# A change to a kernel

A Trainium2 kernel in raw Bass. Each change is traced through the code before it is run; then its result is given, and at the end why.

## The inputs

From the reference program:

~~~python
D_MODEL = 1024
BATCH = 1
SEQ = 512
DEPTH = 1
HEAD_DIM = 64
N_FOX_HEADS = 8
N_SB_HEADS = 8
FOX_WIDTH = N_FOX_HEADS * HEAD_DIM
SB_WIDTH = N_SB_HEADS * HEAD_DIM
MIX_WIDTH = FOX_WIDTH + SB_WIDTH
IN_COLS = 3 * FOX_WIDTH + 3 * SB_WIDTH + N_FOX_HEADS
Q_BLOCK = 128
N_MEM = 256
N_MEM_HEADS = 4
MEM_HEAD_DIM = D_MODEL // N_MEM_HEADS
D_FF = ((8 * D_MODEL // 3 + 255) // 256) * 256
CONV_WIDTH = 3
EPS = 1e-6
DEPTH_2 = 2
CHUNK = 64
N_A = DEPTH_2 // 2
N_B = DEPTH_2 - N_A
GMLP_BLOCK = 128
GATE_DIM = 2 * D_MODEL
A_GROUPS = 8
A_GROUP_DIM = GATE_DIM // A_GROUPS
B_HEADS = 8
QK_NOPE = 128
QK_ROPE = 64
V_HEAD = 128
Q_LORA = 384
KV_LORA = 256
ROPE_THETA = 10000.0
D_FF_2 = 4 * D_MODEL
_drawn_inputs = setup_inputs
def setup_inputs(seed=0):
    out = dict(first_inputs(seed))
    for name, value in second_inputs(seed + 1).items():
        if name != "x":
            out[name + "_2"] = value
    return out
def setup_inputs(seed=0):
    import zlib
    import numpy as np
    out = dict(_drawn_inputs(seed))
    spreads = {}
    factors = {'fox_out_g': 4.748,
     'sb_out_g': 4.637,
     'xattn_norm_g': 8.0,
     'mem_norm_g': 8.0,
     'ffn_norm_g': 4.35,
     'conv_b': 4.477,
     'a_ln_v_g_2': 4.817,
     'a_ln_v_b_2': 8.0,
     'b_q_norm_g_2': 8.0,
     'kv_src_norm_g_2': 4.44,
     'kv_a_norm_g_2': 3.653}
    for name, (base, spread) in spreads.items():
        noise = np.random.default_rng([zlib.crc32(name.encode()), seed]).standard_normal(out[name].shape)
        drawn = base * np.exp(spread * noise) if base else spread * noise
        out[name] = __import__('jax').numpy.asarray(drawn.astype(out[name].dtype))
    for name, factor in factors.items():
        out[name] = (out[name] * factor).astype(out[name].dtype)
    return out
~~~

## The kernel

This version passes the check below. Parts that the changes do not touch are left out, as marked.

~~~python
from contextlib import ExitStack
import numpy as np
import concourse.bass as bass
from concourse import mybir
F32 = mybir.dt.float32
F32R = mybir.dt.float32r
I32 = mybir.dt.int32
ALU = mybir.AluOpType
ACT = mybir.ActivationFunctionType
AX = mybir.AxisListType
P = 128
S = 512
D = 1024
KT = D // P
TT = S // P
NMEM = 256
MT = NMEM // P
HEADS = 8
HD = 64
# ... lines 20 to 30 left out
SLOT = 2048
COLS = 256
PIECES = 2
# ... lines 34 to 50 left out
def weight_stream(w):
    def columns(name, first, n=COLS, tiles=2):
        v = w[name].rearrange("(k p) n -> p k n", p=P)
        def parts(raw):
            return [(raw.rearrange("p (k n) -> p k n", n=COLS)[:, :, 0:n], v[:, :, first:first + n])]
        return SLOT, tiles, parts, max(n, P)
    def rows(name, granule):
# ... lines 58 to 61 left out
    def quarter(name, granule, half, tiles=4):
# ... lines 63 to 66 left out
    def tokens(name, block):
        return [quarter(name, 0, block, tiles=1), quarter(name, 1, block, tiles=3)]
# ... lines 69 to 83 left out
    def kv_heads(c):
        v = w["kv_w_b_2"].rearrange("(k p) n -> p k n", p=P)
        return SLOT, 8, lambda raw: [(raw.rearrange("p (k n) -> p k n", k=2), v[:, :, 1024 * c:1024 * c + 1024])], 0
    def mlp(up, down):
        u = lambda g: columns(up, COLS * g)
        return [x for n in range(8) for x in (u(2 * n), u(2 * n + 1), quarter(down, n, 0), quarter(down, n, 1))]
    g = lambda n: columns("w_up", COLS * n)
    v = lambda n: columns("w_up", D_FF + COLS * n)
# ... lines 92 to 99 stand in the diff
    for n in range(5):
        out += [g(2 * n + 1), v(2 * n + 1), g(2 * n + 2), v(2 * n + 2)] + down("w_down", n)
    out += [rows("w_down", 10)]
    gate_u = [columns("a_w_in_2", COLS * c) for c in range(8)]
    for n in range(4):
        out += [("tiles", 2)] * (n == 3) + tokens("a_w_in_2", GATE // 512 + n)
    out += [("tiles", 2)]
    out += gate_u[0:7] + [("tiles", 4)] + gate_u[7:8]
    for n in range(4):
        first, second = down("a_w_out_2", n)
        out += [first, ("tiles", 4 if n < 3 else 0), second]
    not_shared = sum(item[0] != "tiles" for item in out)
# ... lines 112 to 114 left out
    out += [x for p in range(4) for x in (q_heads(p), ("tiles", 1))] + [kv_heads(c) for c in range(2)]
# ... lines 116 to 118 left out
def build(nc, w, out):
    x_in, mem_in = w["x"], w["mem"]
    freq = nc.inline_tensor(np.tile((np.float32(10000.0) ** (-np.arange(0, ROPE, 2, dtype=np.float32)
                                    / np.float32(ROPE))).astype(np.float32), 4).reshape(P, 1), name="inv_freq")
    with ExitStack() as ctx:
        def sb(name, shape, dt=F32):
            return ctx.enter_context(nc.sbuf_tensor(name, shape, dt))
        def sem(name):
            return ctx.enter_context(nc.semaphore(name))
        raw = sb("raw", [P, 2, SLOT])
        w_hi = sb("w_hi", [P, 2, SLOT], F32R)
        w_lo = sb("w_lo", [P, 2, SLOT], F32R)
        x = sb("resid", [P, KT, S])
        h_hi = sb("h_hi", [P, KT, S], F32R)
# ... lines 133 to 136 left out
        ident = sb("ident", [P, P])
# ... lines 138 to 140 left out
        rstd = sb("rstd", [P, 2, S])
        rstd_col = sb("rstd_col", [P, 12])
# ... lines 143 to 151 left out
        x_stage, mem_stage = at(0, TT, D), at(14336, MT, D)
        vec_stage = at(12288, 3, P)
        mem_t = at(19456, KT, NMEM)
        sq_mem, sq_x = at(16384, KT, NMEM), at(8192, KT, S)
# ... lines 156 to 164 left out
        f_z, f_a = at(12800, S), at(13312, S)
# ... lines 166 to 176 left out
        OUT_PIECES = [(half, t) for half in range(2) for t in range(TT)]
        neg_max, row_sum, row_inv = small[:, 0:2], small[:, 2:4], small[:, 4:6]
        eps_t, invf, phase = small[:, 6:7], small[:, 7:8], small[:, 8:9]
        one_col, b_forget = small[:, 9:10], small[:, 10:11]
        mix0_gain = small[:, 24:32]
        ln_mv, ln_std = small[:, 12:20].rearrange("p (t s) -> p t s", s=2), small[:, 20:24]
        bias_of = [biases[:, j:j + 1, :] for j in range(4)]
# ... lines 184 to 193 stand in the diff
        consts = sem("consts")
        masks_ready = sem("masks_ready")
        w_loaded = [sem("w_loaded0"), sem("w_loaded1")]
        w_hi_done = sem("w_hi_done")
        w_split = sem("w_split")
        w_split_pool = sem("w_split_pool")
        tile_full = sem("tile_full")
        tile_taken = sem("tile_taken")
        vec_t = sem("vec_t")
        hi_done = sem("hi_done")
        h_ready = sem("h_ready")
        g_ready = sem("g_ready")
        sq_done = sem("sq_done")
# ... lines 207 to 209 left out
        own = sem("own")
        act_own = sem("act_own")
        act_out = sem("act_out")
# ... lines 213 to 221 left out
        c_ready = sem("c_ready")
# ... lines 223 to 235 left out
        def quarter_view(t, slot):
            return t[:, slot, :].rearrange("p (k n) -> p k n", k=4)
        def gain(name, i=0):
            c = COLUMN[name] + i
            return vec[:, c:c + 1]
# ... lines 241 to 254 left out
        GROUP = {"fox": HEADS, "sb": HEADS, "mem": 2, "mla": TT}
        def keys(kind, i):
            return NMEM if kind == "mem" else P * (i + 1)
        CHUNKS, ENDS, LOADS = [], [], []
        passed, loads = 0, [0, 0]
        stream, NOT_SHARED = weight_stream(w)
# ... lines 261 to 267 stand in the diff
        SHARED = [c >= NOT_SHARED for c in range(len(CHUNKS))]
        def by_vector(chunks):
            return PIECES * chunks - sum(SHARED[:chunks])
        def by_pool(chunks):
            return sum(SHARED[:chunks])
        def split_piece(c, j):
            size, _, _, used = CHUNKS[c]
            at = slice(j * size // PIECES, (j + 1) * size // PIECES)
            views = [t[:, c % 2, at] for t in (w_hi, w_lo, raw)]
            if 0 < used < COLS:
                views = [t.rearrange("p (k n) -> p k n", n=COLS)[:, :, 0:used] for t in views]
            return views
        block = ctx.enter_context(nc.Block())
        @block.sync
# ... lines 282 to 291 stand in the diff
                    sp.wait_ge(w_split, by_vector(c - 1))
                    if SHARED[c - 2]:
                        sp.wait_ge(w_split_pool, by_pool(c - 1))
                for dst, src in parts(raw[:, c % 2, :]):
                    sp.dma_start(dst, src).then_inc(w_loaded[c % 2], 16)
            for k in range(4):
                half, t = OUT_PIECES[2 * k]
                sp.wait_ge(out_vector, k + 1)
                sp.wait_ge(out_scalar, k + 1)
                cut = slice(512 * half, 512 * half + 512)
                sp.dma_start(out.rearrange("(t p) n -> p t n", p=P)[:, t:t + 2, cut], out_stage[:, t:t + 2, cut])\
                  .then_inc(stored, 16)
            sp.wait_ge(stored, 16 * 4)
        @block.gpsimd
        def _(pool):
# ... lines 307 to 320 left out
            G.tensor_copy(masks[:, 0, :], ident[:]).then_inc(masks_ready, 1)
# ... lines 322 to 324 left out
            pool.wait_ge(masks_ready, 2)
            G.affine_select(out=masks[:, STRICT, :], in_=biases[:, 1, :], compare_op=ALU.is_gt, fill=MASKED, base=0,
                            pattern=[[-1, P]], channel_multiplier=1).then_inc(masks_ready, 1)
# ... lines 328 to 334 stand in the diff
                pool.dma_start(fox_k[HD:HD + 1, h, :], f_z[h:h + 1, :]).then_inc(c_loaded, 16)
            pool.wait_ge(s_full, len(BLOCKS))
            of_pair = fox_q.rearrange("p (a j) n -> p j a n", j=2)
            G.memset(of_pair[HD:P, 0, :, :], 0.0).then_inc(q_filled, 1)
            G.memset(of_pair[0:HD, 1, :, :], 0.0).then_inc(q_filled, 1)
            for c in range(NOT_SHARED, len(CHUNKS)):
                hi, lo, src = split_piece(c, 1)
                pool.wait_ge(w_hi_done, PIECES * c + 2)
                G.tensor_tensor(lo, src, hi.bitcast(F32), ALU.subtract).then_inc(w_split_pool, 1)
        @block.tensor
        def _(pe):
            chunk, tile, h_n, g_n, stats = Count(), Count(), Count(), Count(), Count()
            unit, group = Count(), Count()
            def wait_chunk():
                pe.wait_ge(w_split, by_vector(chunk.n + 1))
                if SHARED[chunk.n]:
                    pe.wait_ge(w_split_pool, by_pool(chunk.n + 1))
            def next_bank():
                if tile.n >= 4:
                    pe.wait_ge(tile_taken, tile.n - 3)
                return tile_bank[tile.n % 4]
            def full(last):
                last.then_inc(tile_full, 1)
                tile.n += 1
            def split_sum(dst, stationary, moving, arrive=None, part=None):
                n = len(stationary)
                for k in part or range(n):
                    (a_hi, a_lo), (b_hi, b_lo) = stationary[k], moving[k]
                    if arrive is not None:
                        pe.wait_ge(h_ready, arrive + k + 1)
                    nc.tensor.matmul(dst, a_hi, b_hi, start=(k == 0), stop=False)
                    nc.tensor.matmul(dst, a_hi, b_lo, start=False, stop=False)
                    last = nc.tensor.matmul(dst, a_lo, b_hi, start=False, stop=(k == n - 1))
                return last
            def h_tiles(n=KT, first=0, cut=slice(0, S)):
                return [(h_hi[:, first + k, cut], h_lo[:, first + k, cut]) for k in range(n)]
            def mem_tiles(cut=slice(0, NMEM)):
                views = [t[:].rearrange("p a b -> p (a b)").rearrange("p (k n) -> p k n", n=NMEM) for t in (g_hi, g_lo)]
                return [(views[0][:, k, cut], views[1][:, k, cut]) for k in range(KT)]
# ... lines 374 to 386 stand in the diff
                if half == 0 and ks[0] == 0:
                    pe.wait_ge(tile_taken, first + t - 3)
                for k in ks:
                    if arrive is not None and t == 0:
                        pe.wait_ge(h_ready, arrive + 4 * half + k + 1)
                    (a_hi, a_lo), = h_tiles(1, 4 * half + k, slice(P * t, P * t + P))
# ... lines 393 to 401 left out
            def by_token(arrive=None, between=lambda: None):
                first = tile.n
                for half in range(2):
                    for t in range(TT):
                        token_part(first, half, t, range(4), arrive)
                    if half == 0:
                        between()
            def back(granule, tiles=range(KT), in_h=False):
                p = granule % 2
                if tiles[0] == 0:
                    wait_chunk()
                    if in_h:
                        pe.wait_ge(h_ready, h_n.n + 2)
# ... lines 415 to 418 left out
                moving = h_tiles(2, 2 * granule) if in_h else \
# ... lines 420 to 425 left out
            def down():
                moving = [(g_hi[:, k, :], g_lo[:, k, :]) for k in range(4)]
                wait_chunk()
                first = tile.n
                for k in range(4):
                    pe.wait_ge(g_ready, g_n.n + k + 1)
                    for n in range(4):
                        if k == 0:
                            pe.wait_ge(tile_taken, first + n - 3)
                        last = split_sum(tile_bank[(first + n) % 4][:], w_tiles(4, slice(P * n, P * n + P), quarter_view),
                                         moving, part=range(k, k + 1))
# ... lines 437 to 445 left out
            def stat(acc, tokens=S, by_col=False, bank=stat_bank, col_at=0):
                pe.wait_ge(acc_ready, stats.n + 1)
                if group.n:
                    pe.wait_ge(o_taken, group.n)
                if stats.n:
                    pe.wait_ge(std_done, stats.n)
                if bank is not None:
                    last = nc.tensor.matmul(bank[:, 0:tokens], ones[:], acc, start=True, stop=True)
                for t in range(tokens // P if by_col else 0):
                    last = nc.tensor.matmul(col_bank[:, col_at + t:col_at + t + 1], acc[:, P * t:P * t + P], ones[:, 0:1],
# ... lines 456 to 469 stand in the diff
                first, first_group = unit.n, group.n
                v_end = tile.n
                for s in range(n + 3):
                    if s < n:
                        u = first + s
                        if s == 0 or late(s - 1) != late(s):
                            pe.wait_ge(tile_taken, v_end - v_tiles - late(s))
# ... lines 477 to 479 left out
                        scores(h, i, s_bank[u % 2][:, 0:keys(kind, i)]).then_inc(s_full, 1)
                    if 0 <= s - 3 < n:
# ... lines 482 to 484 left out
                        if s == 3 and v_tiles:
                            pe.wait_ge(tile_taken, v_end)
# ... lines 487 to 506 left out
            def several(ops):
                for j, (dst, a, b, first, last) in enumerate(ops):
                    ins = nc.tensor.matmul(dst, a, b, start=first, stop=last)
                return ins
            pe.wait_ge(consts, CONSTANTS)
            pe.wait_ge(vec_loaded, 16)
            for g, rows in enumerate(VECTORS):
# ... lines 514 to 520 stand in the diff
                    wait_chunk()
                dst = next_bank()[:, 0:NMEM] if quarter == 0 else tile_bank[tile.n % 4][:, 0:NMEM]
                last = split_sum(dst, w_tiles(KT, slice(P * j, P * j + P)), mem_tiles(),
                                 part=range(2 * quarter, 2 * quarter + 2))
                if quarter == 3:
                    full(last)
# ... lines 527 to 545 left out
            def fox_scores(h, i, dst):
                return several([(dst, fox_q[0:HD + 1, h, P * i:P * i + P], fox_k[0:HD + 1, h, 0:P * (i + 1)], True, False),
                                hide(dst, i, CAUSAL)])
            def sb_scores(h, i, dst):
                return several([(dst, fox_q[:, h, P * i:P * i + P], sb_k[:, h // 2, 0:P * (i + 1)], True, False),
                                hide(dst, i, STRICT)])
# ... lines 552 to 567 stand in the diff
            pe.wait_ge(q_filled, 1)
            pe.wait_ge(masks_ready, 4)
            values_first = tile.n + KT
# ... lines 571 to 593 left out
            def of_fox(half, piece):
                n, ks = piece // 2, range(2 * (piece % 2), 2 * (piece % 2) + 2)
                if piece == 0:
                    wait_chunk()
                    pe.wait_ge(tile_taken, fox_end)
# ... lines 599 to 612 left out
            moving = [(g_hi[:, k, :], g_lo[:, k, :]) for k in range(4)]
            wait_chunk()
            first = tile.n
            for k in range(4):
                pe.wait_ge(tile_taken, sb_end - 3 + k)
                for n in range(4):
                    if k == 0:
                        pe.wait_ge(tile_taken, first + n - 3)
                    last = split_sum(tile_bank[(first + n) % 4][:], w_tiles(4, slice(P * n, P * n + P), quarter_view),
                                     moving, part=range(k, k + 1))
# ... lines 623 to 685 left out
            def out_half(n, half):
                wait_chunk()
                for c in range(4):
                    dst = next_bank()
                    for k in range(4):
                        if half == 0 and c == 0:
                            pe.wait_ge(g_ready, g_n.n + k + 1)
                        last = split_sum(dst[:], w_tiles(4, slice(P * c, P * c + P), quarter_view),
                                         [(GATED_HI[n][:, q, :], GATED_LO[n][:, q, :]) for q in range(4)],
                                         part=range(k, k + 1))
# ... lines 696 to 732 left out
            pe.wait_ge(h_ready, h_n.n + 3)
# ... lines 734 to 746 left out
            pe.wait_ge(h_ready, h_n.n + 2)
# ... lines 748 to 774 left out
            for q, (half, t) in enumerate(OUT_PIECES):
                if t == 0:
                    pe.wait_ge(y_ready, 4 * half + 4)
                if q < 4:
                    pe.wait_ge(tile_taken, tile.n - 3 + q)
# ... lines 780 to 788 left out
        def _(dve):
            V = nc.vector
            tile, hi_n, g_n, mine, stats, acts, made = (Count() for _ in range(7))
            sq_n, unit, group = Count(), Count(), Count()
            def keep_order(ins):
                ins.then_inc(own, 1)
                mine.n += 1
            def settle():
                dve.wait_ge(own, mine.n)
            low_n = Count()
            def split_low(pieces=PIECES):
                for _ in range(pieces):
                    if low_n.n < PIECES * len(CHUNKS):
                        c, j = low_n.n // PIECES, low_n.n % PIECES
                        low_n.n += 1
                        if j == 0 or not SHARED[c]:
                            hi, lo, src = split_piece(c, j)
                            dve.wait_ge(w_hi_done, PIECES * c + j + 1)
                            V.tensor_tensor(lo, src, hi.bitcast(F32), ALU.subtract).then_inc(w_split, 1)
            def take(fn):
                dve.wait_ge(tile_full, tile.n + 1)
                b = tile_bank[tile.n % 4]
                fn(b).then_inc(tile_taken, 1)
                tile.n += 1
            def low_half(lo, hi, src, scale, ready):
                dve.wait_ge(hi_done, hi_n.n + 1)
                hi_n.n += 1
                if scale is None:
                    V.tensor_tensor(lo, src, hi.bitcast(F32), ALU.subtract).then_inc(ready, 1)
                else:
                    V.scalar_tensor_tensor(lo, src, scale, hi.bitcast(F32), ALU.mult, ALU.subtract).then_inc(ready, 1)
            def lo_h(n, name):
                g = mix0_gain[:, n:n + 1] if name == "final, mix0" else gain(name, n)
                low_half(h_lo[:, n, :], h_hi[:, n, :], x[:, n, :], g, h_ready)
            def lo_g(granule, j, src):
                p = 2 * (granule % 2) + j
                low_half(g_lo[:, p, :], g_hi[:, p, :], src, None, g_ready)
                g_n.n += 1
# ... lines 827 to 835 stand in the diff
                    ins = V.tensor_tensor(s[:, 0:m, :], s[:, 0:m, :], s[:, n - m:n, :], ALU.add)
                    n -= m
                    if n > 1:
                        keep_order(ins)
                        settle()
                ins.then_inc(acc_ready, 1)
# ... lines 842 to 877 left out
            def attention(kind, units, out_group, between):
                n, per = len(units), GROUP[kind]
                first = unit.n
                for s in range(n + 4):
                    if 0 <= s - 2 < n:
# ... lines 883 to 889 left out
                        elif kind == "sb":
# ... lines 891 to 896 left out
                            V.tensor_tensor(prob[:, u % 2, 0:nk], prob[:, u % 2, 0:nk],
                                            stick[:, S - nk + 1:S + 1], ALU.mult).then_inc(p_ready, 1)
# ... lines 899 to 911 left out
                    if 0 <= s - 3 < n and (s - 3) % per == per - 1:
                        dve.wait_ge(pv_done, first + s - 3 + 1)
                        out_group((s - 3) // per, o_bank)
                        group.n += 1
                    if kind in ("fox", "sb"):
                        between(s)
                unit.n += n
# ... lines 919 to 931 stand in the diff
            def mem_values_of(c):
                def two_tokens(b):
                    for t in range(MT):
                        last = V.tensor_scalar(mem_v[:, t, COLS * c:COLS * c + COLS], b[:, COLS * t:COLS * t + COLS],
# ... lines 936 to 942 stand in the diff
                            r = slice(HD * j, HD * j + HD)
                            last = V.scalar_tensor_tensor(fox_q[rows(r), 2 * n + j, :], b[r, :], HD ** -0.5,
# ... lines 945 to 953 stand in the diff
                            r = slice(HD * j, HD * j + HD)
# ... lines 955 to 962 stand in the diff
                    if n % 2:
                        each_chunk(n // 2)
# ... lines 965 to 994 stand in the diff
                    split_low()
            def mixed_group(kind):
# ... lines 997 to 1008 left out
            def normed():
                acts.n += 1
                dve.wait_ge(act_out, acts.n)
# ... lines 1012 to 1022 left out
            def beside_fox(s):
# ... lines 1024 to 1026 left out
                for t in range(TT):
                    if s == SB_VALUES_AT[8 + 2 * t + 1] + 1:
                        head_values(sb_v, t)
                if s in FOX_PIECES:
                    split_low(1)
# ... lines 1032 to 1038 stand in the diff
            def beside_sb(s):
                if 1 <= s < 3:
                    take_mixed(h_hi, h_lo, "fox_out_g", 2 * s - 2)
                    take_mixed(h_hi, h_lo, "fox_out_g", 2 * s - 1)
# ... lines 1043 to 1094 left out
            def gated(pair):
                def w_col(name, j):
                    return gain(name, 2 * pair + (j % 2) + 22 * (j // 2))
                for j in range(4):
                    acts.n += 1
                    dve.wait_ge(act_out, acts.n)
                    keep_order(V.scalar_tensor_tensor(conv_y[:, j, :], conv_u[:, j, 1:S + 1], w_col("conv_w1", j),
                                                      conv_y[:, j, :], ALU.mult, ALU.add))
                for j in range(4):
                    dve.wait_ge(own, mine.n - 3 + j)
                    V.scalar_tensor_tensor(conv_y[:, j, :], conv_u[:, j, 0:S], w_col("conv_w0", j),
                                           conv_y[:, j, :], ALU.mult, ALU.add).then_inc(t_made, 1)
# ... lines 1107 to 1109 left out
                for j in range(2):
                    acts.n += 1
                    dve.wait_ge(act_out, acts.n)
# ... lines 1113 to 1139 left out
            for both, a, m in pairs:
                ins = V.tensor_tensor(both, both, a, ALU.mult)
# ... lines 1142 to 1157 left out
            dve.wait_ge(tile_taken, tile.n)
# ... lines 1159 to 1163 left out
            dve.wait_ge(act_out, acts.n)
# ... lines 1165 to 1313 left out
            def add_squares(n):
                dve.wait_ge(sq_done, sq_n.n + n + 1)
                settle()
                ins = V.tensor_tensor(sq[:, 0, :], sq[:, 0, :], sq[:, n, :], ALU.add)
# ... lines 1318 to 1341 left out
            dve.wait_ge(act_out, acts.n)
            def rotated(n, others=lambda: None):
# ... lines 1344 to 1348 left out
                dve.wait_ge(tile_taken, tile.n)
# ... lines 1350 to 1398 left out
            V.reciprocal(rstd_col[:, 0:4], rstd_col[:, 0:4]).then_inc(t_made, 1)
            made.n += 1
            dve.wait_ge(t_made, made.n)
            for q in range(0, len(OUT_PIECES), 2):
                half, t = OUT_PIECES[q]
                dve.wait_ge(out_full, q + 1)
                V.tensor_scalar(out_stage[:, t, 512 * half:512 * half + 512], out_banks(tile.n)[q][:],
                                rstd_col[:, t:t + 1], None, ALU.mult).then_inc(out_vector, 1)
        @block.scalar
        def _(act):
# ... lines 1409 to 1414 stand in the diff
            high_n = Count()
            def split_high(pieces=PIECES):
                for _ in range(pieces):
# ... lines 1418 to 1424 stand in the diff
                        A(hi, src, ACT.Copy).then_inc(w_hi_done, 1)
                        high_n.n += 1
            def beside(steps):
                return lambda s: split_high(1) if s + 1 in steps else None
            def taken(n=1):
                tile.n += n
                act.wait_ge(tile_taken, tile.n)
            def squares(s, n, src):
                A(s[:, n, :], src, ACT.Square).then_inc(sq_done, 1)
            def high_half(dst, src, scale=1.0):
                A(dst, src, ACT.Copy, scale=scale).then_inc(hi_done, 1)
                hi_n.n += 1
            def prep(n, name, s=None):
                if name == "final, mix0":
                    high_half(h_hi[:, n, :], x[:, n, :], mix0_gain[:, n:n + 1])
                elif name:
                    high_half(h_hi[:, n, :], x[:, n, :], gain(name, n))
                squares(sq if s is None else s, n, x[:, n, :])
                if not name:
                    A(y_final[:, n, :], x[:, n, :], ACT.Copy, scale=gain("final_norm_g_2", n)).then_inc(y_ready, 1)
# ... lines 1445 to 1461 left out
            def down(last=False, name=None, then=lambda: None):
# ... lines 1463 to 1470 left out
                act.wait_ge(tile_full, tile.n)
# ... lines 1472 to 1479 left out
            def attention(kind, units, n_after=lambda s: None, n_group=lambda g: None):
                n, per = len(units), GROUP[kind]
                first = unit.n
                for s in range(n + 4):
                    if 0 <= s - 2 < n:
# ... lines 1485 to 1490 left out
                        A(prob_t[:, u % 2, 0:nk], pt_bank[:, 0:nk], ACT.Copy).then_inc(pt_taken, 1)
                    if s < n:
# ... lines 1493 to 1501 left out
                        src, dst = s_bank[u % 2][:, 0:nk], prob[:, u % 2, 0:nk]
                        if kind == "sb":
                            A(dst, src, ACT.Sigmoid)
                            A(keep[:, u % 2, 0:nk], src, ACT.Sigmoid, scale=-1.0).then_inc(s_taken, 1)
                        else:
                            total = row_sums[:, u:u + 1] if kind == "fox" else row_sum[:, u % 2:u % 2 + 1]
                            A(dst, src, ACT.Exp, bias=neg_max[:, u % 2:u % 2 + 1], accum_out=total).then_inc(s_taken, 1)
                    if 0 <= s - 3 < n and (s - 3) % per == per - 1:
                        n_group((s - 3) // per)
# ... lines 1511 to 1532 stand in the diff
            act.wait_ge(act_own, 1)
            A(f_a[0:8, :], f_a[0:8, :], ACT.Exp, scale=-1.0).then_inc(act_own, 1)
# ... lines 1535 to 1542 stand in the diff
            def squares_of_group(first_group, steps):
                def fn(s):
                    if s >= 11 and (s - 4) % HEADS == HEADS - 1:
                        g = (s - 4) // HEADS
                        act.wait_ge(o_taken, first_group + g + 1)
                        A(squared, mixed[:, g, :], ACT.Square, accum_out=mix_ss[:, g:g + 1]).then_inc(act_own, 1)
                    if s + 1 in steps:
                        split_high(1)
                return fn
            def mixed_root(n):
                act.wait_ge(act_own, n)
                A(mix_rs, mix_ss, ACT.Sqrt, scale=1.0 / 512, bias=eps_t).then_inc(act_out, 1)
                acts.n += 1
            def high_of_mixed(hi, name, n):
                act.wait_ge(tile_full, tile.n + 1)
                A(hi[:, n, :], tile_bank[tile.n % 4][:], ACT.Copy, scale=gain(name, n)).then_inc(hi_done, 1)
# ... lines 1559 to 1588 left out
            def mem_split(g):
                if g % 2:
                    act.wait_ge(o_taken, start_group + g + 1)
                    if g // 2 >= 2:
                        act.wait_ge(tile_full, start_tile + 8 * (g // 2 - 1))
# ... lines 1594 to 1599 left out
            def up(granule):
                for j in range(4):
# ... lines 1602 to 1605 left out
                    A(conv_y[:, j, :], conv_u[:, j, 2:], ACT.Identity, scale=gain("conv_w2", c),
                      bias=gain("conv_b", c)).then_inc(act_out, 1)
                    acts.n += 1
                made.n += 4
                for j in range(2):
                    act.wait_ge(t_made, made.n - 3 + j)
                    A(conv_s[:, j, :], conv_y[:, j, :], ACT.Silu).then_inc(act_out, 1)
# ... lines 1613 to 1625 left out
            for n in range(KT):
                A(sq_normed[:, n, :], x[:, n, :], ACT.Square, scale=gain("final_norm_g", n)).then_inc(sq_done, 1)
# ... lines 1628 to 1631 left out
            def gelu_values(n):
                for t in range(TT):
# ... lines 1634 to 1637 left out
                    A(v, v, ACT.Gelu).then_inc(act_out, 1)
                    acts.n += 1
            def gelu_u(n):
                A(gm_u[:, n, :], gm_u[:, n, :], ACT.Gelu).then_inc(act_out, 1)
# ... lines 1642 to 1650 left out
            A(ln_std, ln_std, ACT.Sqrt, bias=eps_t).then_inc(act_out, 1)
# ... lines 1652 to 1755 left out
def kernel(**inputs):
# ... lines 1757 to 1768 left out
    rows = dict(a)
# ... lines 1770 to 1789 left out
~~~

## The check

Each version is built for the chip and then run in the instruction-level simulator with its race detector on. The run must end, and the outputs must be finite and agree with the reference within bounds. A version can fail by a data race, a semaphore race, a deadlock, NaN or inf, wrong values, a read of memory that it has not written, or a refusal by the build. The simulator fills memory that was never written with NaN and refuses most reads of bytes that still belong to an earlier tile.

## Change 1, to the kernel above

~~~diff
--- before.py
+++ after.py
@@ -92,8 +92,9 @@
     w_in = lambda kind, n=2: [columns("w_in", HEADS * HD * kind + COLS * c) for c in range(n)]
     mkv = lambda *cs: [columns("w_mkv", COLS * c, tiles=2 if c < 4 else 1) for c in cs]
     down = lambda name, n: [quarter(name, n, half) for half in range(2)]
-    out = [("tiles", KT)] + w_in(0) + [("tiles", KT), columns("w_in", 6 * HEADS * HD, n=HEADS, tiles=1)]
-    out += w_in(1) + tokens("w_in", 2) + mkv(0, 1, 2, 3) + tokens("w_in", 5) + w_in(3) + w_in(4)
+    out = tokens("w_in", 0) + [columns("w_in", 6 * HEADS * HD, n=HEADS, tiles=1)]
+    out += [columns("w_in", HEADS * HD, tiles=3), columns("w_in", HEADS * HD + COLS, tiles=6), ("tiles", 2)]
+    out += tokens("w_in", 2) + mkv(0, 1, 2, 3) + tokens("w_in", 5) + w_in(3) + w_in(4)
     out += [("tiles", 4)] + mkv(4, 5, 6, 7) + down("w_out", 0) + [("tiles", 4)] + down("w_out", 1)
     out += [columns("w_mq", COLS * c) for c in range(4)] + [rows("w_mo", c) for c in range(4)]
     out += [g(0), v(0)]
@@ -184,10 +185,16 @@
         ln_part = biases.rearrange("p a b -> p (a b)")[:, 0:24].rearrange("p (c s) -> p c s", s=6)
         bank = [ctx.enter_context(nc.psum_tensor(f"bank{i}", [P, S], F32)) for i in range(8)]
         tile_bank, s_bank, pt_bank, o_bank = bank[0:4], bank[4:6], bank[6], bank[7]
-        col_bank, stat_bank = pt_bank, o_bank
+        col_bank, stat_bank, f_bank = pt_bank, o_bank, s_bank[1]
+        x_bank = [s_bank[1], pt_bank, o_bank, s_bank[0]]
         vec_loaded = sem("vec_loaded")
         mem_loaded = sem("mem_loaded")
         x_loaded = [sem(f"x_loaded{c}") for c in range(4)]
+        w_first = [sem("w_first0"), sem("w_first1")]
+        x_full = sem("x_full")
+        x_copied = sem("x_copied")
+        x_read = sem("x_read")
+        f_full = sem("f_full")
         f_loaded = sem("f_loaded")
         gm_loaded = sem("gm_loaded")
         pos_loaded = sem("pos_loaded")
@@ -261,7 +268,7 @@
         for item in stream:
             passed += item[1]
             if item[0] != "tiles":
-                loads[len(CHUNKS) % 2] += 16 * len(item[2](raw[:, 0, :]))
+                loads[len(CHUNKS) % 2] += 16 * (len(CHUNKS) > 0) * len(item[2](raw[:, 0, :]))
                 LOADS.append(loads[len(CHUNKS) % 2])
                 CHUNKS.append(item)
                 ENDS.append(passed)
@@ -282,10 +289,15 @@
         def _(sp):
             x_cols = x_in.rearrange("(t p) n -> p t n", p=P)
             for c, (_, _, parts, _) in enumerate(CHUNKS):
-                if c == 1:
-                    for q in range(4):
+                if c == 0:
+                    v = w["w_in"].rearrange("(k p) n -> p k n", p=P)
+                    for j in range(2):
+                        sp.dma_start(quarter_view(raw, 0)[:, 2 * j:2 * j + 2, :], v[:, 2 * j:2 * j + 2, 0:512])\
+                          .then_inc(w_first[j], 16)
+                        q = 2 * j
                         sp.dma_start(x_stage[:, :, 256 * q:256 * q + 256], x_cols[:, :, 256 * q:256 * q + 256])\
                           .then_inc(x_loaded[q], 16)
+                    continue
                 if c == 2:
                     sp.dma_start(mem_stage, mem_in.rearrange("(t p) n -> p t n", p=P)).then_inc(mem_loaded, 16)
                 if c >= 2:
@@ -328,7 +340,8 @@
             pool.wait_ge(masks_ready, 3)
             G.tensor_copy(masks[:, CHUNKED, :], biases[:, 2, :]).then_inc(masks_ready, 1)
             pool.wait_ge(masks_ready, 4)
-            pool.wait_ge(tile_full, KT)
+            pool.wait_ge(x_full, KT)
+            pool.wait_ge(tile_full, 4)
             G.memset(fox_q[HD:HD + 1, :, :], 1.0).then_inc(q_filled, 1)
             pool.wait_ge(c_ready, 1)
             for h in range(HEADS):
@@ -374,13 +387,14 @@
             def w_tiles(n, cut, view=cols_view):
                 slot = chunk.n % 2
                 return [(view(w_hi, slot)[:, k, cut], view(w_lo, slot)[:, k, cut]) for k in range(n)]
-            def by_feature(tiles=2, moving=None, arrive=None, n_tokens=S):
+            def by_feature(tiles=2, moving=None, arrive=None, n_tokens=S, first=0, pair=False):
                 wait_chunk()
-                for j in range(tiles):
+                for j in range(first, tiles):
                     dst = next_bank()[:, 0:n_tokens]
                     full(split_sum(dst, w_tiles(KT, slice(P * j, P * j + P)), moving or h_tiles(),
                                    arrive if j == 0 else None))
-                chunk.n += 1
+                if tiles == 2 or not pair:
+                    chunk.n += 1
             def token_part(first, half, t, ks, arrive=None):
                 if t == 0 and ks[0] == 0:
                     wait_chunk()
@@ -456,14 +470,6 @@
                                             start=True, stop=True)
                 last.then_inc(stat_full, 1)
                 stats.n += 1
-            def turn(src, n_tok_tiles, tokens, loaded):
-                for n in range(KT):
-                    if n % (KT // len(loaded)) == 0:
-                        pe.wait_ge(loaded[n * len(loaded) // KT], 16)
-                    b = next_bank()
-                    for t in range(n_tok_tiles):
-                        last = nc.tensor.transpose(b[:, P * t:P * t + P], src[:, t, P * n:P * n + P], ident[:])
-                    full(last)
             def attention(kind, units, scores, values, n_after=lambda s: None, v_tiles=0, late=lambda s: 0):
                 n = len(units)
                 per = GROUP[kind]
@@ -514,7 +520,24 @@
                 n = sum(r for _, r in rows)
                 last = nc.tensor.transpose(s_bank[0][:, P * g:P * g + n], vec_stage[0:n, g, :], ident[0:n, 0:n])
             last.then_inc(vec_t, 1)
-            turn(x_stage, TT, S, x_loaded)
+            def turn_x(n):
+                if n % 2 == 0:
+                    pe.wait_ge(x_loaded[n // 2], 16)
+                if n == 3:
+                    pe.wait_ge(own, 1)
+                if n >= 4:
+                    pe.wait_ge(x_copied, n - 3)
+                    pe.wait_ge(x_read, n - 3)
+                for t in range(TT):
+                    last = nc.tensor.transpose(x_bank[n % 4][:, P * t:P * t + P], x_stage[:, t, P * n:P * n + P], ident[:])
+                last.then_inc(x_full, 1)
+            def turn_mem(n):
+                if n == 0:
+                    pe.wait_ge(mem_loaded, 16)
+                b = next_bank()
+                for t in range(MT):
+                    last = nc.tensor.transpose(b[:, P * t:P * t + P], mem_stage[:, t, P * n:P * n + P], ident[:])
+                full(last)
             def mem_keys(piece):
                 j, quarter = piece % 8 // 4, piece % 4
                 if piece % 8 == 0:
@@ -552,16 +575,39 @@
             def head_values(v):
                 return lambda h, i, pt: several([(o_bank[:, HD * h:HD * h + HD], pt[:, P * k:P * k + P],
                                                   v[:, k, HD * h:HD * h + HD], k == 0, k == i) for k in range(i + 1)])
-            by_feature(arrive=h_n.n)
+            def first_part(n, k):
+                if n == 0 and k % 2 == 0:
+                    pe.wait_ge(w_split, k // 2 + 1)
+                if n == 0:
+                    pe.wait_ge(h_ready, k + 1)
+                cut = slice(P * n, P * n + P)
+                stationary = [tuple(quarter_view(v, q // 4)[:, q % 4, cut] for v in (w_hi, w_lo)) for q in range(KT)]
+                return split_sum(tile_bank[n][:], stationary, h_tiles(), part=range(k, k + 1))
+            turn_x(0)
+            turn_x(1)
+            for k in range(4):
+                for n in range(4):
+                    first_part(n, k)
+                turn_x(k + 2)
+            turn_x(6)
+            turn_x(7)
+            for n in range(4):
+                for k in range(4, KT):
+                    last = first_part(n, k)
+                full(last)
+                if n == 2:
+                    stat(sq_x[:, 0, :], by_col=True)
+            chunk.n += 2
             h_n.n += KT
-            stat(sq_x[:, 0, :], by_col=True)
-            by_feature()
-            turn(mem_stage, MT, NMEM, [mem_loaded])
-            by_feature(1)
-            by_feature()
-            by_feature()
-            stat(sq_mem[:, 0, :], NMEM, by_col=True)
-            by_token()
+            wait_chunk()
+            pe.wait_ge(x_copied, KT)
+            split_sum(f_bank[:], w_tiles(KT, slice(0, P)), h_tiles()).then_inc(f_full, 1)
+            chunk.n += 1
+            for n in range(4):
+                by_feature(first=n % 2, tiles=n % 2 + 1, pair=True)
+                turn_mem(2 * n)
+                turn_mem(2 * n + 1)
+            by_token(between=lambda: stat(sq_mem[:, 0, :], NMEM, by_col=True))
             pe.wait_ge(h_ready, h_n.n + KT)
             h_n.n += KT
             pe.wait_ge(c_loaded, 16 * HEADS)
@@ -827,9 +873,12 @@
             def lows_done():
                 if g_n.n:
                     dve.wait_ge(g_ready, g_n.n)
-            def sum_squares(s, n_tiles):
-                sq_n.n += n_tiles
-                dve.wait_ge(sq_done, sq_n.n)
+            def sum_squares(s, n_tiles, done=None):
+                if done is None:
+                    sq_n.n += n_tiles
+                    dve.wait_ge(sq_done, sq_n.n)
+                else:
+                    dve.wait_ge(done, n_tiles)
                 n = n_tiles
                 while n > 1:
                     m = n // 2
@@ -919,13 +968,24 @@
             dve.wait_ge(vec_t, 1)
             keep_order(V.tensor_copy(vec[:], s_bank[0][:, 0:NVEC]))
             settle()
-            split_low()
-            for n in range(KT):
-                take(lambda b: V.tensor_copy(x[:, n, :], b[:]))
-                if n:
-                    lo_h(n - 1, "attn_norm_g")
-            lo_h(KT - 1, "attn_norm_g")
-            sum_squares(sq_x, KT)
+            def take_x(n):
+                dve.wait_ge(x_full, n + 1)
+                V.tensor_copy(x[:, n, :], x_bank[n % 4][:]).then_inc(x_copied, 1)
+            def lo_x(n):
+                dve.wait_ge(x_copied, n + 1)
+                lo_h(n, "attn_norm_g")
+            split_low(1)
+            take_x(0)
+            lo_x(0)
+            split_low(1)
+            for n in range(1, KT):
+                take_x(n)
+                if n >= 2:
+                    lo_x(n - 1)
+                if n in (5, 7):
+                    split_low(1)
+            lo_x(KT - 1)
+            sum_squares(sq_x, KT, done=x_read)
             split_low()
             def mem_keys(n):
                 take(lambda b: V.tensor_tensor(mem_k[:, n, :], b[:, 0:NMEM], rstd[:, 1, 0:NMEM], ALU.mult))
@@ -936,7 +996,7 @@
                                                rstd_col[:, 4 + t:5 + t], None, ALU.mult)
                     return last
                 take(two_tokens)
-            def head_queries(rows, each_chunk=lambda: None):
+            def head_queries(rows, then):
                 for n in range(4):
                     def two_heads(b):
                         for j in range(2):
@@ -945,9 +1005,8 @@
                                                           rstd[r, 0, :], ALU.mult, ALU.mult)
                         return last
                     take(two_heads)
-                    if n % 2:
-                        each_chunk()
-            def fox_keys(each_chunk):
+                    then(n)
+            def fox_keys(then):
                 for n in range(4):
                     def two_heads(b):
                         for j in range(2):
@@ -955,8 +1014,7 @@
                             last = V.tensor_tensor(fox_k[0:HD, 2 * n + j, :], b[r, :], rstd[r, 0, :], ALU.mult)
                         return last
                     take(two_heads)
-                    if n % 2:
-                        each_chunk(n // 2)
+                    then(n)
             def sb_keys(each_chunk):
                 for n in range(4):
                     take(scaled(sb_k[:, n, :], rstd[:, 0, :]))
@@ -965,30 +1023,37 @@
             def head_values(v, t):
                 take(lambda b: V.tensor_scalar(v[:, t, :], b[:], rstd_col[:, t:t + 1], None, ALU.mult))
             finish_rstd(rstd[:, 0, :], rstd_col[:, 0:4])
-            head_queries(lambda r: slice(0, HD), lambda: split_low())
-            for n in range(KT):
-                take(lambda b: V.tensor_copy(mem_t[:, n, :], b[:, 0:NMEM]))
-            take(lambda b: V.tensor_tensor(f_z[0:8, :], b[0:8, :], rstd[0:8, 0, :], ALU.mult))
-            dve.wait_ge(tile_taken, tile.n)
+            head_queries(lambda r: slice(0, HD), lambda n: split_low() if n == 1 else None)
+            dve.wait_ge(f_full, 1)
+            keep_order(V.tensor_tensor(f_z[0:8, :], f_bank[0:8, :], rstd[0:8, 0, :], ALU.mult))
+            settle()
             dve.wait_ge(f_loaded, 16)
             V.tensor_scalar(f_z[0:8, :], f_z[0:8, :], b_forget[0:8], None, ALU.add).then_inc(t_made, 1)
             made.n += 1
             m_hi, m_lo = (t[:].rearrange("p a b -> p (a b)").rearrange("p (k n) -> p k n", n=NMEM) for t in (g_hi, g_lo))
-            for n in range(KT):
-                low_half(m_lo[:, n, :], m_hi[:, n, :], mem_t[:, n, :], gain("mem_norm_g", n), h_ready)
-            split_low()
+            def lows_of_mem(pair):
+                for n in (2 * pair, 2 * pair + 1):
+                    low_half(m_lo[:, n, :], m_hi[:, n, :], mem_t[:, n, :], gain("mem_norm_g", n), h_ready)
+            def beside_keys(n):
+                if n != 2:
+                    split_low()
+                for k in (2 * n, 2 * n + 1):
+                    take(lambda b: V.tensor_copy(mem_t[:, k, :], b[:, 0:NMEM]))
+                if n:
+                    lows_of_mem(n - 1)
+                if n == 0:
+                    acts.n += 1
+                    dve.wait_ge(act_out, acts.n)
+                    keep_order(V.tensor_scalar(f_z[0:8, :], f_z[0:8, :], 0.0, None, ALU.min))
+                    settle()
+                    keep_order(V.tensor_tensor(f_a[0:8, :], f_a[0:8, :], f_z[0:8, :], ALU.subtract))
+                    settle()
+                    V.tensor_tensor_scan(f_z[0:8, :], one_col[0:8].to_broadcast([8, S]), f_a[0:8, :], 0.0,
+                                         ALU.mult, ALU.add).then_inc(c_ready, 1)
+            fox_keys(beside_keys)
+            lows_of_mem(3)
             sum_squares(sq_mem, KT)
-            acts.n += 1
-            dve.wait_ge(act_out, acts.n)
-            keep_order(V.tensor_scalar(f_z[0:8, :], f_z[0:8, :], 0.0, None, ALU.min))
-            settle()
-            keep_order(V.tensor_tensor(f_a[0:8, :], f_a[0:8, :], f_z[0:8, :], ALU.subtract))
-            settle()
-            V.tensor_tensor_scan(f_z[0:8, :], one_col[0:8].to_broadcast([8, S]), f_a[0:8, :], 0.0,
-                                 ALU.mult, ALU.add).then_inc(c_ready, 1)
-            fox_keys(lambda c: split_low() if c == 0 else None)
             finish_rstd(rstd[:, 1, 0:NMEM], rstd_col[:, 4:6])
-            split_low()
             for t in range(TT):
                 head_values(fox_v, t)
                 if t == 0:
@@ -1032,7 +1097,7 @@
             split_low()
             attention("fox", BLOCKS, mixed_group("fox"), beside_fox)
             normed()
-            head_queries(lambda r: r, lambda: split_low())
+            head_queries(lambda r: r, lambda n: split_low() if n % 2 else None)
             sb_keys(lambda c: split_low() if c == 0 else None)
             keep_order(V.memset(stick[:, S:S + 1], 1.0))
             settle()
@@ -1409,6 +1474,10 @@
             A = nc.scalar.activation
             tile, hi_n, made, stats, acts, unit = (Count() for _ in range(6))
             act.dma_start(vec_stage, w["vectors"]).then_inc(vec_loaded, 16)
+            for q in (1, 3):
+                act.dma_start(x_stage[:, :, 256 * q:256 * q + 256],
+                              x_in.rearrange("(t p) n -> p t n", p=P)[:, :, 256 * q:256 * q + 256])\
+                   .then_inc(x_loaded[q], 16)
             act.dma_start(b_forget[0:8], w["b_forget"].rearrange("(p a) -> p a", a=1)).then_inc(f_loaded, 16)
             act.dma_start(invf, freq[:] if not hasattr(freq, "ap") else freq.ap()).then_inc(pos_loaded, 16)
             act.wait_ge(consts, CONSTANTS)
@@ -1418,7 +1487,9 @@
                     if high_n.n < PIECES * len(CHUNKS):
                         c, j = high_n.n // PIECES, high_n.n % PIECES
                         hi, _, src = split_piece(c, j)
-                        if j == 0:
+                        if c == 0:
+                            act.wait_ge(w_first[j], 16)
+                        elif j == 0:
                             act.wait_ge(w_loaded[c % 2], LOADS[c])
                             if c >= 2:
                                 act.wait_ge(tile_full, ENDS[c - 2])
@@ -1511,22 +1582,19 @@
                     n_after(s)
                 unit.n += n
             m_hi = g_hi[:].rearrange("p a b -> p (a b)").rearrange("p (k n) -> p k n", n=NMEM)
-            split_high()
+            A(rstd_col[:, 11:12], eps_t, ACT.Copy)
+            split_high(1)
             act.wait_ge(own, 1)
             for n in range(KT):
-                taken()
-                prep(n, "attn_norm_g", sq_x)
+                act.wait_ge(x_full, n + 1)
+                high_half(h_hi[:, n, :], x_bank[n % 4][:], gain("attn_norm_g", n))
+                A(sq_x[:, n, :], x_bank[n % 4][:], ACT.Square).then_inc(x_read, 1)
+                if n in (0, 3, 5):
+                    split_high(1)
             split_high()
             root(rstd[:, 0, :], rstd_col[:, 0:4], stat_bank[:], col_bank[:, 0:4], D)
             split_high()
-            split_high()
             tile.n += 4
-            for n in range(KT):
-                taken()
-                high_half(m_hi[:, n, :], mem_t[:, n, :], gain("mem_norm_g", n))
-                squares(sq_mem, n, mem_t[:, n, :])
-            split_high()
-            tile.n += 1
             made.n += 1
             act.wait_ge(t_made, made.n)
             A(f_a[0:8, :], f_z[0:8, :], ACT.Abs).then_inc(act_own, 1)
@@ -1535,8 +1603,15 @@
             act.wait_ge(act_own, 2)
             A(f_a[0:8, :], f_a[0:8, :], ACT.Ln, bias=one_col[0:8]).then_inc(act_out, 1)
             acts.n += 1
-            tile.n += 4 + 4
-            split_high()
+            for n in range(4):
+                if n != 2:
+                    split_high()
+                tile.n += 1
+                for k in (2 * n, 2 * n + 1):
+                    taken()
+                    high_half(m_hi[:, k, :], mem_t[:, k, :], gain("mem_norm_g", k))
+                    squares(sq_mem, k, mem_t[:, k, :])
+            tile.n += 4
             root(rstd[:, 1, 0:NMEM], rstd_col[:, 4:6], stat_bank[:, 0:NMEM], col_bank[:, 0:2], D)
             split_high()
             split_high()
~~~

### Trace

1. The diff, in order.
- Stream: chunks 0 and 1 become `tokens("w_in", 0)`, then the forget chunk, then two key chunks with tiles 3 and 6.
- Banks and semaphores: `f_bank` is bank 5 and `x_bank` is banks 5, 6, 7, 4. New semaphores are `w_first`, `x_full`, `x_copied`, `x_read` and `f_full`.
- `loads` skips chunk 0.
- SP loads chunk 0 in halves plus x quarters 0 and 2. ACT loads quarters 1 and 3.
- Pool waits `x_full` 8 and `tile_full` 4.
- PE: `by_feature` gains `first`/`pair`. `turn` is replaced by `turn_x`/`turn_mem`, and the opening order is new.
- DVE: `sum_squares` takes `done`. There are `take_x`, `lo_x`, an interleaved `beside_keys` and moved `split_low` calls.
- ACT: reads x from PSUM. Its `split_high` calls move.

2. Chunk 0 load. `quarter_view(raw, 0)[:, 2*j:2*j+2, :]` fills elements 1024j to 1024j+1023, which is piece j. ACT waits `w_first[j]` 16. `LOADS[0]` is 0, `LOADS[1]` is 16 and `LOADS[2]` is 16, matching chunk 0 on its own semaphores. Closed.

3. x banks. n = 0, 1, 2, 3 use banks 5, 6, 7, 4. Bank 4 held the vector transposes, and `pe.wait_ge(own, 1)` at n = 3 orders that copy. n = 4 waits `x_copied` 1 and `x_read` 1; n = 7 waits 4 and 4. Reuse is guarded on both readers.

4. Can the opening stall? PE turns 0 and 1, then k = 0 waits `w_split` 1 and `h_ready` 1. DVE supplies both from `split_low(1)` and `lo_x(0)`. `turn_x(2)` then lets `take_x(2)` and `lo_x(1)` give `h_ready` 2 for k = 1. At k = 3, `lo_x(3)` gives `h_ready` 4 after `take_x(4)`, whose turn followed k = 2. k = 4 needs `w_split` 3, from the DVE call at n = 5, fed by ACT's call at n = 3. It advances.

5. First stat. Banks 6 and 7 were last x banks at n = 5 and 6. `acc_ready` follows DVE's waits on `x_copied` 8 and `x_read` 8, so both readers are done. `sq_done` is not advanced for x and `sq_n` is not either, so memory still waits 8. The forget product in bank 5 follows that stat too.

6. Is ACT's read of `x_bank[n % 4]` ordered with DVE's `take_x(n)`? Both wait only `x_full` n+1. They are two reads of one bank, and the Trainium skill (PSUM) says ScalarE and VectorE reads together can collide on the chip. The values do not conflict, and whether the detector reports two reads is not visible. This stays open as a possible fault.

7. Tile counts. ENDS: c0 1, c1 4, c2 5, c3 8, c4 14, then two extra tiles to 16, c5 17, c6 20, c7 22. PE: queries 1 to 4, key0 5, memory 6 and 7, key1 8, memory 9 and 10, key2 11, memory 12 and 13, key3 14, memory 15 and 16. Key1 finishes c3 at 8 and key3 finishes c4 at 14. The forget product has no tile, but precedes tile 5 on PE. c0's half of the contraction finishes before tile 1 is full. `by_feature` advances `chunk.n` only when `tiles == 2`, on n = 1 and 3. DVE takes in the same order, and ACT ends at 16 + 4. All agree.

8. Forget columns: only 8 columns are loaded while 128 are split. The rest of raw slot 0 holds chunk 0's full 2048 elements, so it is finite. The DVE read of bank 5 precedes `c_ready`, hence `c_loaded`, before PE's scores reuse the bank.

9. Weight-split budget, before the fox attention. Old ACT: c0; c1 after the x loop; c2 and c3 after root; c4 after memory; c5; then c6 and c7 after the second root. That is 8 chunks through line 1542. New ACT: pieces 1 + 3 make 2 chunks; one after the loop makes 3; one after root makes 4; `n != 2` adds three to make 7; the two kept calls make 9. Does DVE move by the same amount?

10. Old DVE: c0, c1, c2 and c3 in `head_queries`, c4, c5 in `fox_keys`, c6 after `finish_rstd`, c7 at `t == 0`, c8 just before `attention("fox", ...)`: 9 chunks. New DVE: four pieces make 2, then 3, then 4 at n = 1, then 7 in `beside_keys`, c7 at `t == 0`, c8 before attention: still 9. So ACT has gained one chunk relative to DVE.

11. Is the gain harmless? In the old kernel DVE waited `w_hi_done` 18 for c8 before its attention loop. ACT's Exp takes `neg_max` as bias, and DVE has to enter that loop to make it (the writing line is left out). ACT's 8 printed chunks were therefore followed by at least one more among left-out lines 1559 to 1588, before the first fox Exp. Those lines are unchanged, so ACT now reaches c9 there.

12. Consequence of c9. `act.wait_ge(tile_full, ENDS[c - 2])` with c = 9 waits for `ENDS[7]` = 22. After `by_token` PE stands at 20. Tiles 21 and 22 are the first two memory-key tiles, each made of four quarter pieces: `mem_keys(piece)` uses `piece % 8 // 4` and `piece % 4`, so tile 22 needs pieces 0 to 7. The piece shape is that of work placed between attention steps; the calling lines are left out. Scores use `s_bank[u % 2]`, so by step 2 PE needs ACT's `s_taken`. ACT is held before its first Exp, PE runs at most a few steps, and DVE waits on both.

13. Could another path release tile 22? SP is not the block: c9's load needs `w_split` 16, already given by c7. DVE can split c8 and take bank tiles. Only pieces issued before step 2 could raise `tile_full`, and eight of them that early is unlikely when four chunks' pieces are spread across attention steps. Even if the first wait passed, every later `beside` piece on ACT would run a chunk early against tiles that PE has not reached.

14. Weighing. Rearranged loads, x banks and tile totals close. The simultaneous bank reads are a possible report of uncertain standing. The extra `split_high` chunk makes ACT wait on key tiles whose production needs ACT, and with the passing code's balance that stall is met on every schedule. The left-out call sites keep some doubt. The forecast is a hang.

Verdict before the run: it deadlocks (chance of passing: 33 in 100).

### Result

The version failed with a data race.

~~~text
PsumBankConflict: PSUM bank conflict (core 0): Activation READ(bank5) and the earlier DVE READ(bank5) both use PSUM bank 5, partitions 0-31, and nothing orders them: the earlier instruction is DVE instruction #3 and engine Activation is only synchronized with DVE instructions through #1.
Prior Instruction I-11202 : DVE TensorCopy wait:S[x_full]>=1 out=[dt.float32@resid_set:[[4096, 128], [1, 512]]] in=[dt.float32@bank5_set:[[512, 128], [1, 512]]]  update:S[x_copied]++1
Current Instruction I-14448 : ACT Activation wait:S[x_full]>=1 out=[dt.float32r@h_hi_set:[[4096, 128], [1, 512]]] in=[dt.float32@bank5_set:[[512, 128], [1, 512]], 0, dt.float32@vec_set:[[309, 128], [1, 1]], 0] func=ActivationFunctionType.Copy  update:S[hi_done]++1
~~~

## Trying a fix

Step 6 found it: on bank 5, DVE's `TensorCopy` (#3) and ACT's `h_hi` Copy wait only `x_full`; ACT knows DVE through #1. ACT must wait `x_copied`, keeping its PSUM reads. Steps 9 to 12 likely hold a second fault: one surplus ACT `split_high()`, also removed.

~~~diff
--- before.py
+++ after.py
@@ -1587,5 +1587,5 @@
             act.wait_ge(own, 1)
             for n in range(KT):
-                act.wait_ge(x_full, n + 1)
+                act.wait_ge(x_copied, n + 1)
                 high_half(h_hi[:, n, :], x_bank[n % 4][:], gain("attn_norm_g", n))
                 A(sq_x[:, n, :], x_bank[n % 4][:], ACT.Square).then_inc(x_read, 1)
@@ -1614,5 +1614,4 @@
             tile.n += 4
             root(rstd[:, 1, 0:NMEM], rstd_col[:, 4:6], stat_bank[:, 0:NMEM], col_bank[:, 0:2], D)
-            split_high()
             split_high()
             def squares_of_group(first_group, steps):
~~~

ACT now reads each bank after DVE's copy, and `turn_x` waits for both before reuse. No cycle arises: `lo_x(n)` follows `take_x(n)`. One split after the second root leaves ACT at 8 chunks, as before the change, and still supplies c7 to DVE at `t == 0`. The chief remaining risk is scratch overlap: `fox_k` is now written among the memory tiles, and its place is left out. Chance of passing: 66 in 100.

The patched version passed the check.

The run confirms the patched kernel in the simulator, though not on a chip. Waiting for `x_copied` cures the conflict: DVE's copy precedes ACT's reads, which stay in PSUM. It gives up the overlap of DVE's copy and ACT's reads on one bank. The try says that ACT must wait, but `take_x(n)` waiting for `x_read` at n + 1 would order the pair as well; that form was not run. The removed `split_high()` was not run alone; its count is printed, but that it would stall rests on left-out lines, so no run proves it a fault.

## Why change 1 failed

Two engines may not touch one PSUM bank and quadrant at once, reads included; the rule comes from the message and from the Trainium skill's PSUM page. Before the change, `taken()` waited for `tile_taken` and `prep` then read `x` in SBUF, so DVE alone read the bank. A run on a chip would go wrong when the reads overlap: the page measures a ScalarE read against a VectorE read as raising `PSUM_COLLISION`, mostly with wrong data.

The trace in hindsight. Step 6 found the exact pair and cited the page, but left the pair open because "The values do not conflict" and the detector's report was not visible. Leaving it open was the false step: unordered reads by two engines of one bank and quadrant are a fault whatever their values. The two identical `x_full` waits were printed, so by that page the pair was already a fault; only that the detector reports two reads had to come from the run.

Step 14 then called it "of uncertain standing" and ranked a later stall above it. The order of events decides otherwise: the unordered pair occurs at the first x tile, long before the attention loop.

The chunk count in steps 9 and 10 holds: by the calls after the second root, ACT has made 9 chunks where the earlier kernel had made 8. The patched version goes back to 8. The hang in steps 11 to 13 rests on left-out lines, and no run had the first fault cured with the surplus still in place; "met on every schedule" was more than the printed lines show.

To carry over. When a change lets a second engine access a PSUM bank, check that waits, direct or through another engine, order it against every other engine's access to the same bank and quadrant, reads included; a shared wait on the producer does not order two readers.
